# A change to a kernel

A Trainium2 kernel in raw Bass. Each change is traced through the code before it is run; then its result is given, and at the end why.

## The inputs

From the reference program:

~~~python
D_MODEL = 1024
BATCH = 1
SEQ = 512
DEPTH = 2
N_MIXERS = 2
N_A = (DEPTH + 1) // 2
N_B = DEPTH // 2
HG_EXPAND = 128
HG_HEADS = D_MODEL // 128
HG_FDIM = HG_HEADS * HG_EXPAND
HG_VDIM = D_MODEL // HG_HEADS
HG_CHUNK = 64
FOX_HEAD_DIM = 64
FOX_HEADS = D_MODEL // FOX_HEAD_DIM
FOX_BLOCK = 128
D_FF = 4 * D_MODEL
N_MOD = 6
EPS = 1e-6
kernel_name = "hybrid_hgrn2_fox_adaln_block"
_drawn_inputs = setup_inputs
def setup_inputs(seed: int = 0) -> dict:
    key = jax.random.key(seed)
    ks = jax.random.split(key, 20)
    D, F = D_MODEL, HG_FDIM
    nrm = jax.random.normal
    return {
        "x": nrm(ks[0], (BATCH, SEQ, D), jnp.float32),
        "c": nrm(ks[1], (BATCH, D), jnp.float32),
        "w_mod": nrm(ks[2], (DEPTH, D, N_MOD * D), jnp.float32) * (0.5 * D ** -0.5),
        "b_mod": nrm(ks[3], (DEPTH, N_MOD * D), jnp.float32) * 0.02,
        "norm1_w": 1.0 + 0.05 * nrm(ks[4], (DEPTH, D), jnp.float32),
        "norm2_w": 1.0 + 0.05 * nrm(ks[5], (DEPTH, D), jnp.float32),
        "hg_w_in": nrm(ks[6], (N_A, D, 2 * F + 2 * D), jnp.float32) * D ** -0.5,
        "hg_w_out": nrm(ks[7], (N_A, D, D), jnp.float32) * D ** -0.5,
        "hg_lb": 0.5 * nrm(ks[8], (DEPTH + 1, F), jnp.float32),
        "hg_gn_w": 1.0 + 0.05 * nrm(ks[9], (N_A, HG_VDIM), jnp.float32),
        "fox_w_in": nrm(ks[10], (N_B, D, 4 * D + FOX_HEADS), jnp.float32) * D ** -0.5,
        "fox_b_f": jax.random.uniform(ks[11], (N_B, FOX_HEADS), jnp.float32, 1.0, 4.0),
        "fox_qn_w": 1.0 + 0.05 * nrm(ks[12], (N_B, FOX_HEAD_DIM), jnp.float32),
        "fox_kn_w": 1.0 + 0.05 * nrm(ks[13], (N_B, FOX_HEAD_DIM), jnp.float32),
        "fox_w_out": nrm(ks[14], (N_B, D, D), jnp.float32) * D ** -0.5,
        "mlp_w1": nrm(ks[15], (DEPTH, D, D_FF), jnp.float32) * D ** -0.5,
        "mlp_w2": nrm(ks[16], (DEPTH, D_FF, D), jnp.float32) * D_FF ** -0.5,
        "final_w": 1.0 + 0.05 * nrm(ks[17], (D,), jnp.float32),
    }
def setup_inputs(seed=0):
    import zlib
    import numpy as np
    out = dict(_drawn_inputs(seed))
    spreads = {}
    factors = {'norm1_w': 3.949,
     'hg_lb': 8.0,
     'hg_gn_w': 4.854,
     'fox_qn_w': 21.494,
     'fox_kn_w': 8.0,
     'norm2_w': 4.5}
    for name, (base, spread) in spreads.items():
        noise = np.random.default_rng([zlib.crc32(name.encode()), seed]).standard_normal(out[name].shape)
        drawn = base * np.exp(spread * noise) if base else spread * noise
        out[name] = __import__('jax').numpy.asarray(drawn.astype(out[name].dtype))
    for name, factor in factors.items():
        out[name] = (out[name] * factor).astype(out[name].dtype)
    return out
~~~

## The kernel

This version passes the check below. Parts that the changes do not touch are left out, as marked.

~~~python
import numpy as np
import concourse.bass as bass
import concourse.mybir as mybir
from concourse.alu_op_type import AluOpType as ALU
from contextlib import ExitStack
F32 = mybir.dt.float32
F32R = mybir.dt.float32r
BF16 = mybir.dt.bfloat16
U8 = mybir.dt.uint8
ACT = mybir.ActivationFunctionType
AX = mybir.AxisListType
P = 128
T = 512
TT = T // P
D = 1024
KT = D // P
EPS = 1e-6
HEADS = 16
DH = 64
# ... lines 20 to 24 left out
HALF = FF // 2 // P
Q_IN, Q_OUT, Q_MLP = 0, 8, 10
LAYER_QUADS = 26
QUADS = 2 * LAYER_QUADS
C_N1, C_N2, C_FIN, C_LB, C_GN, C_QN, C_KN, C_BF, C_BMOD = 0, 16, 32, 40, 64, 65, 66, 67, 68
C_C = C_BMOD + 96
C_ALL = C_C + 8
# ... lines 32 to 38 stand in the diff
        def sem(name):
            return keep.enter_context(nc.semaphore(name))
        def sb(name, shape, dt, ctx=keep):
            return ctx.enter_context(nc.sbuf_tensor(name, shape, dt))
        x = sb("x", [P, KT, T], F32)
        raw = sb("raw", [P, 4, D], F32)
        whi = sb("whi", [P, 4, D], F32R)
        wlo = sb("wlo", [P, 4, D], F32R)
        par = sb("par", [P, C_ALL], F32)
        mod = sb("mod", [P, 96], F32)
        gain = sb("gain", [P, 4 * KT], F32)
# ... lines 50 to 56 stand in the diff
        causal = sb("causal", [P, P], BF16)
        mhalf = sb("mhalf", [P, 32], F32)
        ssq = sb("ssq", [P, 64], F32)
        rst = sb("rst", [P, 64], F32)
        den = sb("den", [P, 64], F32)
        meand = sb("meand", [P, 2], F32)
        scr = [sb(f"scr{i}", [P, T], F32) for i in range(2)]
        sqb = sb("sqb", [P, T], F32)
        acc = sb("acc", [P, T], F32)
        layer0 = ExitStack()
        mring = sb("mring", [P, 2, D], F32, layer0)
        cb = sb("cb", [P, D], F32, layer0)
# ... lines 69 to 72 left out
        h0 = [sb(n, [P, KT, T], F32R, hg) for n in ("h0hi", "h0lo")]
        head0 = ExitStack()
        modf = sb("modf", [P, 2 * KT, D], F32, head0)
        xn = sb("xn", [P, KT, T], F32, head0)
        head0.close()
        hq, hk, hf = (sb(n, [P, 2 * GH, T], F32, hg) for n in ("hq", "hk", "hf"))
        hv = sb("hv", [P, TT, T], F32, hg)
        hgate = sb("hgate", [P, GH, T], F32, hg)
        adiag = sb("adiag", [P, GH, T], F32, hg)
        y0 = [sb(n, [P, KT, T], F32R, hg) for n in ("y0hi", "y0lo")]
        hg.close()
        mlp0 = ExitStack()
        h1 = [sb(n, [P, KT, T], F32R, mlp0) for n in ("h1hi", "h1lo")]
        a0 = [sb(n, [P, HALF, T], F32R, mlp0) for n in ("a0hi", "a0lo")]
# ... lines 87 to 91 left out
        h2 = [sb(n, [P, KT, T], F32R, fox) for n in ("h2hi", "h2lo")]
        qkt = [sb(n, [P, TT, GW], F32, fox) for n in ("qt", "kt")]
        qk_hi = [sb(n, [P, 2, T], F32R, fox) for n in ("qhi", "khi")]
        qk_lo = [sb(n, [P, 2, T], F32R, fox) for n in ("qlo", "klo")]
        vt = sb("vt", [P, TT, 2 * GW], F32, fox)
        gs = sb("gs", [P, 2, T], F32, fox)
        ot = sb("ot", [P, TT, GW], F32, fox)
        prob = sb("prob", [P, 2, T], F32, fox)
        pT = sb("pT", [P, 2, T], F32, fox)
        fb = sb("fb", [P, 2 * FH, T], F32, fox)
        y1 = [sb(n, [P, KT, T], F32R, fox) for n in ("y1hi", "y1lo")]
        fox.close()
        mlp1 = ExitStack()
        a1 = [sb(n, [P, HALF, T], F32R, mlp1) for n in ("a1hi", "a1lo")]
# ... lines 106 to 112 stand in the diff
        x_in = [sem(f"x_in{i}") for i in range(4)]
        par_in, wf_in = sem("par_in"), sem("wf_in")
        modf_in = [sem(f"modf_in{i}") for i in range(2 * KT)]
        mod_in = [sem(f"mod_in{i}") for i in range(2)]
        mod_used = sem("mod_used")
        mod_set = sem("mod_set")
        consts = sem("consts")
# ... lines 120 to 126 stand in the diff
        ac = sem("ac")
        lb_mx, lb_ex = sem("lb_mx"), sem("lb_ex")
        x_sq, x_upd = sem("x_sq"), sem("x_upd")
# ... lines 130 to 136 stand in the diff
        lvl, sel, qup, kup, kread = (sem(n) for n in ("lvl", "sel", "qup", "kup", "kread"))
        off, o_pe, o_ev = (sem(n) for n in ("off", "o_pe", "o_ev"))
        g_sum, g_var, g_rst, g_bc = (sem(n) for n in ("g_sum", "g_var", "g_rst", "g_bc"))
        hgo = sem("hgo")
        y_t, y_hi, y_lo = (sem(n) for n in ("y_t", "y_hi", "y_lo"))
        ff_r, ff_sq, ff_hi, ff_lo = (sem(n) for n in ("ff_r", "ff_sq", "ff_hi", "ff_lo"))
        f_w, f_wl, f_pe, f_ln, f_out, f_dram = (
# ... lines 144 to 155 left out
        TH = T // 2
        NORM0_BANKS = ps[2:4]
# ... lines 158 to 160 left out
        ADD_AT = {1: 0, 2: 9, 3: 16, 4: 25}
        SUMS_BANK = {1: (0, 6), 2: (2, 3), 3: (0, 6), 4: (2, 3)}
        SPREAD_BANK = {1: (4, 5), 2: (2, 3), 3: (4, 5), 4: (2, 3)}
# ... lines 164 to 175 left out
        def t_buf(th, k):
            i = (KT * th + k) % 4
            return scr[i // 2][:, part(i % 2)]
        UNITS = FH * TT
# ... lines 180 to 209 left out
        V, S, G, PE = nc.vector, nc.scalar, nc.gpsimd, nc.tensor
# ... lines 211 to 214 left out
        def cols(t, i):
            return t[:, P * i:P * (i + 1)]
# ... lines 217 to 223 left out
        def _(sp):
            sp.dma_start(par[:, :], params).then_inc(par_in, 16)
            for i in range(4):
                sp.dma_start(x[:, 2 * i:2 * i + 2, :], x_t[:, 2 * i:2 * i + 2, :]).then_inc(x_in[i], 16)
            def first_rows(m):
                sp.dma_start(modf[:, m, :], mod_rows[m]).then_inc(modf_in[m], 16)
# ... lines 230 to 243 left out
            for j in range(4):
                sp.wait_ge(w_lo, j + 1)
                weight(1, j)
                if j < 2:
                    sp.dma_start(mring[:, j, :], mod_rows[16 + j]).then_inc(mod_in[j], 16)
# ... lines 249 to 272 left out
        def _(act):
            def hi_ahead(quad, j):
                act.wait_ge(pe_blk, quad * 4 + j + 1)
                act.wait_ge(raw_in[j], quad * 16 + 32)
                S.activation(whi[:, j, :], raw[:, j, :], ACT.Copy).then_inc(w_hi, 1)
            def upper(n, th, first, end, h, shift):
                for k in range(first, end):
                    act.wait_ge(h_t, h_at(n, th, k))
                    S.activation(h[0][:, k, part(th)], t_buf(th, k), ACT.Identity,
                                 bias=mod[:, shift + k:shift + k + 1]).then_inc(h_hi, 1)
            def square(n, upd, i, add, t, cols_, dst):
                act.wait_ge(x_upd, upd)
                act.wait_ge(x_acc, add)
                S.activation(dst[:, cols_], x[:, t, cols_], ACT.Square).then_inc(x_sq, 1)
            def square_half(n, th, t):
                r, full_ = (0, 4) if from_w_out(n) else (2, 6)
                upd = UPD_AT[r + 3 * (n > 2)] + full_ + (KT - full_) * th + t - full_ + 1
                add = ADD_AT[n] + full_ - 1 + (KT - full_ - 1) * th + t - full_
                square(n, upd, 0, add, t, part(th), sqb)
            act.wait_ge(par_in, 16)
            S.activation(csil[:, :], par[:, C_C:C_C + KT], ACT.Silu).then_inc(cact, 1)
            act.wait_ge(lb_mx, 1)
            S.activation(lbc[:, 24:48], lbc[:, 0:24], ACT.Exp).then_inc(lb_ex, 1)
            for i in range(4):
                act.wait_ge(x_in[i], 16)
# ... lines 298 to 312 stand in the diff
                S.activation(scr[k % 2][:, :], xn[:, k, :], ACT.Identity, scale=gain[:, k:k + 1],
                             bias=mod[:, SH1 + k:SH1 + k + 1]).then_inc(h_32, 1)
                act.wait_ge(h_32, k + 1)
                S.activation(h0[0][:, k, :], scr[k % 2][:, :], ACT.Copy).then_inc(h_hi, 1)
            first_hi(0)
            first_hi(1)
# ... lines 319 to 321 left out
            for k in range(1, KT):
                if k >= SCALES:
                    m = KT + k
                    act.wait_ge(scale_mul, k - SCALES + 1)
                    S.activation(modf[:, m, :], modf[:, m, :], ACT.Copy,
                                 accum_out=mod[:, m:m + 1]).then_inc(scale_sum, 1)
                upper_0(k)
            def hg_dense(s, b):
                n = 6 + 8 * s + b
                g, j = s + 1, b % 2
                at = 2 * (g % 2) + j
# ... lines 333 to 335 left out
                if b < 2:
                    S.activation(hgate[:, j, :], ps[6 + j][:, :], ACT.Silu).then_inc(ev_g, 1)
                elif b < 4:
                    if g >= 2:
                        act.wait_ge(y_t, 2 * (g - 2) + 2)
                    S.activation(hq[:, at, :], ps[4 + j][:, :], ACT.Silu).then_inc(ev_q, 1)
                elif b < 6:
                    S.activation(hf[:, at, :], ps[6 + j][:, :], ACT.Sigmoid)
                    S.activation(hk[:, at, :], ps[6 + j][:, :], ACT.Sigmoid, scale=-1.0).then_inc(ev_f, 1)
                elif b == 7:
                    for i in range(2):
                        S.activation(hv[:, 2 * i:2 * i + 2, GW * (g % 2):GW * (g % 2) + GW],
                                     ps[(4 if g else 2) + i][:, :].rearrange("p (t v) -> p t v", v=GW), ACT.Copy).then_inc(ev_v, 1)
                if s >= 0 or b >= 6:
                    hi_ahead(n // 4, n % 4)
            def hg_core(s, slot):
                p0 = 2 * (s % 2)
                if slot == 9:
                    for j in range(GH):
                        act.wait_ge(lvl, 20 * s + 18 + 2)
                        S.activation(hf[:, p0 + j, :], ps[j][:, :], ACT.Copy)
                        S.activation(hk[:, p0 + j, 256:512], ps[2][:, 256 * j:256 * j + 256], ACT.Copy).then_inc(off, 1)
                elif slot == 10:
                    for j in range(GH):
                        act.wait_ge(o_pe, 2 * s + j + 1)
                        S.activation(hk[:, p0 + j, :], ps[3 - j][:, :], ACT.Square)
                        S.activation(hq[:, p0 + j, :], ps[3 - j][:, :], ACT.Copy).then_inc(o_ev, 1)
                elif slot == 12:
                    for j in range(GH):
                        act.wait_ge(y_t, 2 * s + j + 1)
                        S.activation(y0[0][:, 2 * s + j, :], scr[j][:, :], ACT.Copy).then_inc(y_hi, 1)
# ... lines 367 to 414 left out
            def mlp(layer, a, h, shift):
                base = layer * LAYER_QUADS + Q_MLP
                for half in range(2):
                    with act.Fori(0, 4) as q:
                        for j in range(4):
                            act.wait_ge(pe_blk, (q + base + 8 * half) * 4 + j + 1)
# ... lines 421 to 423 left out
                            S.activation(scr[j % 2][:, :], ps[j][:, :], ACT.Relu).then_inc(ff_r, 1)
                            hi_ahead(q + base + 8 * half, j)
                            act.wait_ge(ff_sq, ff_n + 1)
                            S.activation(tile(a[0], q * 4 + j), scr[j % 2][:, :], ACT.Copy).then_inc(ff_hi, 1)
                    if layer == 0 and half:
                        act.wait_ge(wf_in, 16)
                        S.activation(wfs[0][:, :], wf[:, :], ACT.Copy).then_inc(f_w, 1)
# ... lines 431 to 441 left out
            def fox_evict(s, b):
                n = 4 * L + 6 + 8 * s + b
                g = s + 1
                what, j, bank = dense_of(s, b)
                act.wait_ge(pe_blk, n + 1)
                if what == "g":
                    S.activation(gs[:, j, :], ps[bank + j][:, :], ACT.Copy).then_inc(fx_g, 1)
                elif what in "qk" and j:
                    w = "qk".index(what)
                    for i in range(2):
# ... lines 452 to 457 left out
                        S.activation(qkt[w][:, 2 * i:2 * i + 2, :],
                                     ps[bank + i][:, :].rearrange("p (t v) -> p t v", v=GW),
                                     ACT.Copy).then_inc(fx_q, 1)
                elif what == "v" and j:
                    for i in range(2):
                        S.activation(vt[:, 2 * i:2 * i + 2, GW * (g % 2):GW * (g % 2) + GW],
                                     ps[bank + i][:, :].rearrange("p (t v) -> p t v", v=GW), ACT.Copy).then_inc(fx_v, 1)
# ... lines 465 to 467 left out
            def exponents(s, u):
# ... lines 469 to 472 left out
                S.activation(prob[:, u % 2, 0:n], scr[u % 2][:, 0:n], ACT.Exp, scale=-1.0,
                             bias=small[:, c:c + 1], accum_out=den[:, c:c + 1]).then_inc(s_p, 1)
            def gates(s):
                act.wait_ge(fx_g, 2 * s + 2)
                S.activation(gs[:, :, :], gs[:, :, :], ACT.Sigmoid).then_inc(f_gate, 1)
            def turned_out(s, f, w):
                act.wait_ge(f_tr, turns_done(s, f, w))
                S.activation(qk_hi[w][:, f, :], ps[turn_bank(s, f, w)][:, :], ACT.Copy,
                             scale=(qkw[:, 0:1], par[:, C_KN:C_KN + 1])[w]).then_inc(f_te, 1)
            def y_upper(s):
                for f in range(2):
                    act.wait_ge(fy_t, 2 * s + f + 1)
                    S.activation(y1[0][:, 2 * s + f, :], (acc, sqb)[f][:, :], ACT.Copy).then_inc(fy_hi, 1)
# ... lines 486 to 489 left out
            S.activation(gs[:, 0, :], ps[0][:, :], ACT.Abs, bias=par[:, C_BF:C_BF + 1]).then_inc(ac, 1)
            act.wait_ge(ac, 1)
            S.activation(gs[:, 0, :], gs[:, 0, :], ACT.Exp, scale=-1.0).then_inc(ac, 1)
            act.wait_ge(ac, 2)
            S.activation(gs[:, 0, :], gs[:, 0, :], ACT.Ln, bias=1.0).then_inc(f_ln, 1)
# ... lines 495 to 530 left out
        def _(pool):
# ... lines 532 to 569 left out
            def root(ready, ready_at, n, done, at=0):
                pool.wait_ge(ready, ready_at)
                G.tensor_tensor(rst[:, at:at + n], ssq[:, at:at + n], mhalf[:, 0:n], ALU.pow).then_inc(done, 1)
# ... lines 573 to 580 left out
            pool.wait_ge(cb_in, 2)
            for k in range(SCALES, KT):
                pool.wait_ge(modf_in[KT + k], 16)
                G.tensor_tensor(modf[:, KT + k, :], modf[:, KT + k, :], cb[:, :], ALU.mult).then_inc(scale_mul, 1)
            for s in range(GROUPS):
                p0 = 2 * (s % 2)
                for slot in range(len(ENDS[s])):
                    if 1 <= slot < SPLITS - 1:
                        m = 1 << (slot - 1)
                        shape = [P, T // (2 * m), m]
                        for j in range(GH):
# ... lines 592 to 595 left out
                            G.tensor_tensor(kv[:, :, 0, :], kv[:, :, 0, :], tv[:, :, 1, 0:1].broadcast_to(shape),
                                            ALU.mult).then_inc(kup if last else kread, 1)
                            if not last:
                                pool.wait_ge(kread, 14 * s + 2 * (slot - 1) + j + 1)
                                pool.wait_ge(qup, 18 * s + 2 * slot + j + 1)
                                G.tensor_tensor(tv[:, :, 0, 0], tv[:, :, 0, 0], tv[:, :, 1, 0],
                                                ALU.mult).then_inc(kup, 1)
                    if slot == 11:
                        root(g_var, s + 1, 4 * GH, g_rst)
            def half_root(n, th):
                root(n_var, norm_at(n, th), 2, n_rst, 2 * th)
# ... lines 607 to 617 left out
        def _(pe):
# ... lines 619 to 621 left out
            def product(out, w, k, hh, first, last):
                wh, wl = whi[:, w, P * k:P * k + P], wlo[:, w, P * k:P * k + P]
                PE.matmul(out, wh, hh[0], start=first, stop=False)
                PE.matmul(out, wh, hh[1], start=False, stop=False)
                return PE.matmul(out, wl, hh[0], start=False, stop=last)
            def feature_block(quad, j, bank, h, k0=0, first=True, last=True):
                split(quad, j)
                for k in range(KT):
                    mm = product(ps[bank][:, :], j, k, [h[0][:, k0 + k, :], h[1][:, k0 + k, :]],
                                 first and k == 0, last and k == KT - 1)
                mm.then_inc(pe_blk, 1)
# ... lines 633 to 641 left out
            def spread_c():
                pe.wait_ge(cact, 1)
                for k in range(KT):
                    mm = PE.matmul(cols(ps[k // 4], k % 4), csil[:, k:k + 1].broadcast_to([P, P]), ident[:, :],
                                   start=True, stop=True)
                mm.then_inc(c_bc, 1)
            def norm_0():
# ... lines 649 to 660 stand in the diff
                for t in range(TT):
# ... lines 662 to 676 stand in the diff
                pe.wait_ge(x_sq, squares_at(n, th))
                for i in range(2):
                    PE.matmul(bank[:, i:i + 1], cols(acc, 2 * th + i), meand[:, 0:1], start=i == 0, stop=False,
                              skip_group_check=True)
                for i in range(2):
                    mm = PE.matmul(bank[:, i:i + 1], cols(sqb, 2 * th + i), meand[:, 0:1], start=False, stop=True,
                                   skip_group_check=True)
                mm.then_inc(n_sum, 1)
            def spread(n, th):
                bank = ps[SPREAD_BANK[n][th]]
                pe.wait_ge(n_rst, norm_at(n, th))
                if from_w_out(n) and th == 0:
                    pe.wait_ge(x_upd, UPD_AT[3 * (n > 2)] + 9)
                for i in range(2):
                    mm = PE.matmul(cols(bank, i), rst[:, 2 * th + i:2 * th + i + 1].broadcast_to([P, P]), ident[:, :],
                                   start=True, stop=True)
                mm.then_inc(n_bc, 1)
# ... lines 694 to 703 stand in the diff
                for k in range(4 * half, 4 * half + 4):
                    mm = product(ps[bank][:, :], n % 4, k, [h[0][:, k, :], h[1][:, k, :]], k == 0, k == KT - 1)
                    if between is not None and k == 4 * half + 1:
                        between()
                if half:
                    mm.then_inc(pe_blk, 1)
            def quarter_token(n, quarter, bank, h, between=None):
# ... lines 711 to 713 left out
                for k in (2 * quarter, 2 * quarter + 1):
                    w0 = slice(GW * (k % 4), GW * (k % 4) + GW)
                    for t in range(TT):
                        o = ps[bank + t // 2][:, GW * (t % 2):GW * (t % 2) + GW]
                        hh, hl = cols(h[0][:, k, :], t), cols(h[1][:, k, :], t)
                        PE.matmul(o, hh, whi[:, j, w0], start=k == 0 and t % 2 == 0, stop=False, skip_group_check=True)
                        PE.matmul(o, hl, whi[:, j, w0], start=False, stop=False, skip_group_check=True)
                        mm = PE.matmul(o, hh, wlo[:, j, w0], start=False, stop=k == KT - 1, skip_group_check=True)
# ... lines 722 to 725 left out
            def hg_half(s, i):
                b, half = i // 2, i % 2
                n, g, j = 6 + 8 * s + b, s + 1, b % 2
                if half == 0:
                    if b < 2:
                        pe.wait_ge(ev_f, 2 * s + j + 1)
                    elif b < 4 and g:
                        pe.wait_ge(ev_v, 2 * (g - 1) + 2)
                    elif b in (4, 5) and g:
                        pe.wait_ge(ev_g, 2 * s + j + 1)
                    elif b == 6 and g:
                        pe.wait_ge(ev_q, 2 * g + 2)
                if b < 6:
# ... lines 739 to 745 stand in the diff
                    if k == 0:
                        split(0, j)
# ... lines 748 to 755 stand in the diff
                p0 = 2 * (s % 2)
                for j in range(GH):
                    kk, qq = hk[:, p0 + j, :], hq[:, p0 + j, :]
                    if slot < SPLITS:
                        lv = slot
                        if lv == 0:
# ... lines 762 to 772 left out
                        if lv == 0:
                            for t in range(TT):
                                mm = PE.matmul(cols(ps[j], t), cols(kk, t), cols(qq, t), start=True, stop=True)
                        elif lv == MASKED - 1:
                            m = P // 2
                            for t in range(TT):
                                mm = PE.matmul(ps[j][0:m, P * t + m:P * t + P], kk[:, P * t:P * t + m],
                                               qq[:, P * t + m:P * t + P], start=True, stop=True)
                        elif lv < MASKED - 1:
                            m = 1 << (lv - 1)
                            for t in range(TT):
                                mm = PE.matmul(second_halves(cols(ps[j], t), m), cols(kk, t),
                                               second_halves(cols(qq, t), m), start=True, stop=True)
                        elif lv == 8:
                            PE.matmul(cols(ps[j], 0), cols(kk, 0), cols(qq, 1), start=True, stop=True)
                            mm = PE.matmul(cols(ps[j], 3), cols(kk, 2), cols(qq, 3), start=True, stop=True)
                        else:
                            PE.matmul(ps[j][:, 128:384], cols(kk, 0), qq[:, 256:512], start=True, stop=True)
                            mm = PE.matmul(ps[2][:, 256 * j:256 * j + 256], cols(kk, 1), qq[:, 256:512],
                                           start=True, stop=True)
                        mm.then_inc(lvl, 1)
                    elif slot == 10:
                        pe.wait_ge(off, 2 * s + GH)
                        o, at = ps[3 - j], p0 + j
                        v = [hv[:, t, P * at:P * at + P] for t in range(TT)]
                        f_, k_ = hf[:, at, :], hk[:, at, :]
                        parts = [(0, P, v[0], cols(adiag[:, j, :], 0)), (P, T, v[0], f_[:, 0:384]),
                                 (256, T, v[1], k_[:, 256:512]), (384, T, v[2], f_[:, 384:512])]
                        parts += [(P * t, P * t + P, v[t], cols(adiag[:, j, :], t)) for t in range(1, TT)]
                        for i, (a, b, lhs, rhs) in enumerate(parts):
                            mm = PE.matmul(o[:, a:b], lhs, rhs, start=i == 0, stop=i == len(parts) - 1,
                                           skip_group_check=True)
                        mm.then_inc(o_pe, 1)
                    elif slot == 11:
# ... lines 807 to 850 left out
            def mlp(layer, h, a, n):
                base = layer * LAYER_QUADS + Q_MLP
                for half in range(2):
# ... lines 854 to 870 left out
                    with pe.Fori(first, 4) as q:
                        for j in range(4):
                            pe.wait_ge(ff_r, q * 4 + (32 * layer + 16 * half + j - 3))
                            feature_block(q + base + 8 * half, j, j, h)
                    with pe.Fori(0, 4 - half) as q:
                        for j in range(4):
                            if j % 2 == 0:
                                pe.wait_ge(x_upd, q * 2 + (UPD_AT[3 * layer + 1 + half] + j // 2 - 1))
                            if j < 2:
                                pe.wait_ge(ff_lo, 32 * layer + 16 * half + KT * (j + 1))
# ... lines 881 to 896 left out
            def fox_half(s, i, between=None):
                b, half = i // 2, i % 2
                n, g = 4 * L + 6 + 8 * s + b, s + 1
                what, j, bank = dense_of(s, b)
# ... lines 901 to 919 left out
            def turn(s, f, w):
                bank = ps[turn_bank(s, f, w)]
# ... lines 922 to 937 left out
            def scores(s, pair):
# ... lines 939 to 950 left out
                for b in range(2):
                    PE.matmul(ps[3 * b][:, n - P:n], identb[:, :], causal[:, :],
                              start=False, stop=True, skip_group_check=True).then_inc(s_pe, 1)
# ... lines 954 to 1023 left out
            for s in range(GROUPS):
                for u in range(UNITS):
                    if u % 2 and u + 1 < UNITS:
                        scores(s, (u + 1) // 2)
                    elif u % 2 and s + 1 < GROUPS:
# ... lines 1029 to 1033 left out
                    elif s and u == 0:
# ... lines 1035 to 1056 left out
            sums(4, 1)
            spread(4, 1)
        @block.vector
        def _(dve):
            chain = [0]
            def link(ins):
                chain[0] += 1
                ins.then_inc(dv, 1)
                dve.wait_ge(dv, chain[0])
# ... lines 1066 to 1072 stand in the diff
                                ALU.subtract).then_inc(h_lo, 1)
            def variance(n, th):
                dve.wait_ge(n_sum, norm_at(n, th))
                eps_var(ps[SUMS_BANK[n][th]][:, 0:2], 2, 2 * th).then_inc(n_var, 1)
            def normed_tokens(n, th, first, end, h, shift):
                if first == 0:
                    dve.wait_ge(n_bc, norm_at(n, th))
                for k in range(first, end):
                    if KT * th + k >= 4:
                        dve.wait_ge(h_lo, h_at(n, th, k) - 4)
                    V.scalar_tensor_tensor(out=t_buf(th, k), in0=x[:, k, part(th)],
                                           scalar=gain[:, KT * n + k:KT * n + k + 1],
                                           in1=ps[SPREAD_BANK[n][th]][:, 0:TH], op0=ALU.mult, op1=ALU.mult).then_inc(h_t, 1)
                for k in range(first, end):
                    dve.wait_ge(h_hi, h_at(n, th, k))
                    V.scalar_tensor_tensor(out=h[1][:, k, part(th)], in0=t_buf(th, k),
                                           scalar=mod[:, shift + k:shift + k + 1],
                                           in1=h[0][:, k, part(th)].bitcast(F32), op0=ALU.add,
                                           op1=ALU.subtract).then_inc(h_lo, 1)
            def modulation(mq, j):
# ... lines 1093 to 1096 left out
                V.tensor_tensor_reduce(out=mring[:, s, :], in0=mring[:, s, :], in1=cb[:, :], scale=1.0, scalar=0.0,
                                       op0=ALU.mult, op1=ALU.add, accum_out=dots[:, j:j + 1]).then_inc(mod_used, 1)
                if j == 3:
                    dve.wait_ge(mod_used, mq * 4 + 4)
                    V.tensor_copy(mod[:, bass.ds(mq * 4 + 16, 4)], dots[:, :]).then_inc(mod_set, 1)
# ... lines 1102 to 1106 left out
            def add_bias(lo_, hi_):
                link(V.tensor_tensor(mod[:, lo_:hi_], mod[:, lo_:hi_], par[:, C_BMOD + lo_:C_BMOD + hi_], ALU.add))
            def gains(i, norm_col, scale_col):
                link(V.scalar_tensor_tensor(out=gain[:, KT * i:KT * i + KT], in0=mod[:, scale_col:scale_col + KT],
                                            scalar=1.0, in1=par[:, norm_col:norm_col + KT],
                                            op0=ALU.add, op1=ALU.mult))
# ... lines 1113 to 1116 left out
            lb = [par[:, C_LB + KT * i:C_LB + KT * i + KT] for i in range(3)]
            link(V.tensor_tensor(small[:, 0:8], lb[0], lb[1], ALU.max))
            link(V.tensor_tensor(small[:, 8:16], small[:, 0:8], lb[2], ALU.max))
            for i in range(3):
                ins = V.tensor_tensor(lbc[:, KT * i:KT * i + KT], lb[i], small[:, 8:16], ALU.subtract)
            ins.then_inc(lb_mx, 1)
            V.tensor_scalar(qkw[:, :], par[:, C_QN:C_QN + 1], DH ** -0.5, None, ALU.mult)
            dve.wait_ge(lb_ex, 1)
            link(V.tensor_tensor(small[:, 0:8], lbc[:, 32:40], lbc[:, 40:48], ALU.add))
            link(V.tensor_tensor(small[:, 8:16], small[:, 0:8], lbc[:, 24:32], ALU.add))
            link(V.reciprocal(small[:, 16:24], small[:, 8:16]))
            V.tensor_tensor(lbc[:, 0:8], lbc[:, 24:32], small[:, 16:24], ALU.mult)
            link(V.tensor_tensor(lbc[:, 8:16], small[:, 0:8], small[:, 16:24], ALU.mult))
            V.tensor_scalar(small[:, 24:32], par[:, C_BMOD + SC1:C_BMOD + SC1 + KT], 1.0, None, ALU.add)
            for i in range(4):
                dve.wait_ge(x_in[i], 16)
# ... lines 1133 to 1196 stand in the diff
                    at = 2 * (g % 2) + j
                    dve.wait_ge(ev_f, 2 * g + j + 1)
                    c = 2 * g + j
                    V.tensor_scalar(hf[:, at, :], hf[:, at, :], lbc[:, 8 + c:9 + c], lbc[:, c:c + 1],
                                    ALU.mult, ALU.add)
                    V.tensor_scalar(hk[:, at, :], hk[:, at, :], lbc[:, 8 + c:9 + c], None, ALU.mult).then_inc(kf, 1)
                if s < 0:
                    lower_ahead(n)
                elif n > 6:
# ... lines 1206 to 1209 left out
            def hg_core(s, slot):
                p0 = 2 * (s % 2)
                lv, m = slot, 1 << max(slot - 1, 0)
                for j in range(GH):
                    q, f = hq[:, p0 + j, :], hf[:, p0 + j, :]
                    if slot < SPLITS - 1:
                        dve.wait_ge(lvl, 20 * s + 2 * lv + j + 1)
                        bank = ps[j][:, :].rearrange("p (t q) -> p t q", q=P)
                        ad = adiag[:, j, :].rearrange("p (t q) -> p t q", q=P)
                        if lv == 0:
                            V.tensor_tensor(q, q, f, ALU.mult).then_inc(qup, 1)
                            V.tensor_tensor(ad, bank, ident[:, :].unsqueeze(1).broadcast_to([P, TT, P]),
                                            ALU.mult).then_inc(sel, 1)
# ... lines 1223 to 1225 left out
                        V.tensor_tensor(qv[:, :, 1, :], qv[:, :, 1, :],
                                        tv[:, :, 0, 0:1].broadcast_to([P, T // (2 * m), m]), ALU.mult).then_inc(qup, 1)
                        if lv < MASKED:
                            nb = P // (2 * m)
                            mask = second_halves(masks[:, lv, :], m).unsqueeze(1).broadcast_to([P, TT, nb, m])
# ... lines 1231 to 1233 left out
                    elif slot == 10:
                        dve.wait_ge(o_ev, 2 * s + j + 1)
                        dve.wait_ge(ev_g, 2 * s + j + 1)
                        V.tensor_tensor(hgate[:, j, :], hgate[:, j, :], q, ALU.mult).then_inc(hgo, 1)
# ... lines 1238 to 1240 left out
                elif slot == 12:
                    for j in range(GH):
# ... lines 1243 to 1246 left out
                        V.scalar_tensor_tensor(out=scr[j][:, :], in0=hgate[:, j, :], scalar=par[:, C_GN:C_GN + 1],
                                               in1=ps[1 + 2 * j][:, :], op0=ALU.mult, op1=ALU.mult).then_inc(y_t, 1)
# ... lines 1249 to 1257 left out
            def update(t, bank, cols_, gate):
                V.scalar_tensor_tensor(out=x[:, t, cols_], in0=ps[bank][:, cols_], scalar=mod[:, gate + t:gate + t + 1],
                                       in1=x[:, t, cols_], op0=ALU.mult, op1=ALU.add).then_inc(x_upd, 1)
            def added(square_at, cols_):
                dve.wait_ge(x_sq, square_at)
                V.tensor_tensor(acc[:, cols_], acc[:, cols_], sqb[:, cols_], ALU.add).then_inc(x_acc, 1)
# ... lines 1264 to 1318 left out
            def finished(th):
                dve.wait_ge(n_bc, norm_at(4, th))
                for k in range(KT):
                    V.scalar_tensor_tensor(out=x[:, k, part(th)], in0=x[:, k, part(th)],
                                           scalar=par[:, C_FIN + k:C_FIN + k + 1],
                                           in1=ps[SPREAD_BANK[4][th]][:, 0:TH], op0=ALU.mult, op1=ALU.mult).then_inc(out_t_ready, 1)
            def first_part(q0, gate, start_at):
                with dve.Fori(0, 4) as q:
                    for j in range(0, 4, 2):
                        n = q * 2 + j // 2
                        dve.wait_ge(pe_blk, (q + q0) * 4 + j + 2)
                        V.scalar_tensor_tensor(out=tile(x, n), in0=ps[4 + j // 2][:, :], scalar=col(mod, n + gate),
                                               in1=tile(x, n), op0=ALU.mult, op1=ALU.add).then_inc(x_upd, 1)
# ... lines 1332 to 1343 left out
            def mlp(layer, a, gate, half0, h, shift):
                base = layer * LAYER_QUADS + Q_MLP
                for half in range(2):
                    with dve.Fori(0, 4) as q:
                        for j in range(4):
                            n = q * 4 + (32 * layer + 16 * half + j)
                            dve.wait_ge(ff_r, n + 1)
                            V.tensor_tensor(scr[j % 2][:, :], scr[j % 2][:, :], scr[j % 2][:, :], ALU.mult).then_inc(ff_sq, 1)
# ... lines 1352 to 1368 left out
            def sums(g, w):
                for i in range(2):
                    dve.wait_ge(fx_q, 4 * g + 2 * w + i + 1)
                    V.tensor_reduce(out=ssq[:, 16 * w + 8 * i:16 * w + 8 * i + 8],
                                    in_=(sqb, acc)[i][:, :].rearrange("p (a d) -> p a d", d=DH), axis=AX.X,
                                    op=ALU.add).then_inc(fss, 1)
                    dve.wait_ge(fss, 4 * g + 2 * w + i + 1)
                    at = slice(16 * w + 8 * i, 16 * w + 8 * i + 8)
                    V.tensor_scalar(ssq[:, at], ssq[:, at], 1.0 / DH, EPS, ALU.mult, ALU.add).then_inc(f_var, 1)
            def normed(g, w):
                for i in range(2):
                    dve.wait_ge(f_rst, 4 * g + 2 * w + i + 1)
                    v = qkt[w][:, 2 * i:2 * i + 2, :].rearrange("p t (a d) -> p (t a) d", d=DH)
                    V.tensor_tensor(v, v, rst[:, 16 * w + 8 * i:16 * w + 8 * i + 8].unsqueeze(2).broadcast_to([P, 8, DH]),
                                    ALU.mult).then_inc(f_nrm, 1)
# ... lines 1384 to 1387 left out
            def biased(c):
# ... lines 1389 to 1395 left out
                V.tensor_tensor_reduce(out=scr[b][:, 0:n], in0=ps[3 * b][:, 0:n],
                                       in1=fb[:, FH * (s % 2) + 2 * f + b, 0:n], scale=-1.0, scalar=3e38,
                                       op0=ALU.add, op1=ALU.min, accum_out=small[:, c:c + 1]).then_inc(s_ns, 1)
# ... lines 1399 to 1410 left out
            def heads_out(s, f):
                c = UNITS * s + 2 * TT * f
                over = rst[:, 32 + 8 * f:40 + 8 * f]
                dve.wait_ge(s_pv, c + 2 * TT)
                V.reciprocal(over, den[:, c:c + 2 * TT]).then_inc(s_rd, 1)
# ... lines 1416 to 1418 left out
                for b in range(2):
                    ins = V.tensor_tensor(ot[:, :, P * f + DH * b:P * f + DH * b + DH],
# ... lines 1421 to 1423 left out
                ins.then_inc(s_o, 1)
            def gated(s):
                for f in range(2):
                    dve.wait_ge(ot_tr, 2 * s + f + 1)
                    dve.wait_ge(f_gate, s + 1)
                    V.tensor_tensor((acc, sqb)[f][:, :], ps[2 - f][:, :], gs[:, f, :], ALU.mult).then_inc(fy_t, 1)
# ... lines 1430 to 1440 left out
            V.tensor_tensor_scan(out=gs[:, 1, :], data0=prob[:, 0, :], data1=scr[1][:, :], initial=0.0,
                                 op0=ALU.mult, op1=ALU.add).then_inc(f_out, 1)
# ... lines 1443 to 1452 left out
            for s in range(GROUPS):
                for u in range(UNITS):
# ... lines 1455 to 1469 left out
                    if s + 1 < GROUPS:
                        for w in range(2):
                            if u == 5 + 4 * w:
                                sums(s + 1, w)
# ... lines 1474 to 1488 left out
_INS = ("x_t", "stream", "mod_rows", "w_forget", "params")
def _laid_out(i):
    def feature_block(w, n):
        return w[:, P * n:P * n + P].reshape(KT, P, P).transpose(1, 0, 2).reshape(P, D)
    def token_blocks(w, c0):
        part = w[:, c0:c0 + GW].reshape(2, 4, P, GW).transpose(0, 2, 1, 3)
        return list(part.reshape(2, P, D))
    hg_in, fox_in = i["hg_w_in"][0], i["fox_w_in"][0]
    blocks = []
    for layer in range(2):
        def gate_blocks(g):
            w = (hg_in, fox_in)[layer]
            return [feature_block(w, 24 + 2 * g + j) for j in range(2)]
        for g in range(GROUPS):
            if g and layer == 0:
                blocks += gate_blocks(g - 1)
            if layer == 0:
                for part in (0, 1):
                    blocks += [feature_block(hg_in, 8 * part + 2 * g + j) for j in range(2)]
# ... lines 1508 to 1516 left out
        blocks += [feature_block(w_out, n) for n in range(KT)]
        w1, w2 = i["mlp_w1"][layer], i["mlp_w2"][layer]
        for half in range(2):
            blocks += [feature_block(w1, HALF * half + n) for n in range(HALF)]
            for n in range(KT):
                for s in range(2):
                    k0 = D * (2 * half + s)
# ... lines 1524 to 1531 stand in the diff
        return v.reshape(-1, P).T
    bias = np.zeros((P, 1), np.float32)
    bias[0:HEADS, 0] = i["fox_b_f"][0]
    twice = [np.concatenate([i[n][0], i[n][0]])[:, None] for n in ("fox_qn_w", "fox_kn_w")]
    params = np.concatenate(
        [columns(i["norm1_w"].reshape(-1)), columns(i["norm2_w"].reshape(-1)), columns(i["final_w"]),
         columns(i["hg_lb"].reshape(-1)), i["hg_gn_w"][0][:, None], *twice, bias,
         columns(i["b_mod"].reshape(-1)), columns(i["c"].reshape(-1))], axis=1)
    x_t = np.ascontiguousarray(i["x"][0].T).reshape(KT, P, T).transpose(1, 0, 2)
    return {"x_t": x_t, "stream": stream, "mod_rows": mod_rows,
            "w_forget": feature_block(gate, 0), "params": params}
def kernel(**inputs):
# ... lines 1544 to 1551 left out
    args.append(nc.dram_tensor("out_t", (P, KT, T), F32, kind="ExternalOutput").ap())
# ... lines 1553 to 1555 left out
    return np.ascontiguousarray(got.transpose(2, 1, 0).reshape(1, T, D))
~~~

## The check

Each version is built for the chip and then run in the instruction-level simulator with its race detector on. The run must end, and the outputs must be finite and agree with the reference within bounds. A version can fail by a data race, a semaphore race, a deadlock, NaN or inf, wrong values, a read of memory that it has not written, or a refusal by the build. The simulator fills memory that was never written with NaN and refuses most reads of bytes that still belong to an earlier tile.

## Change 1, to the kernel above

~~~diff
--- before.py
+++ after.py
@@ -32,7 +32,7 @@
 SH1, SC1, G1, SH2, SC2, G2 = (8 * i for i in range(6))
 MASKED = 8
 SPLITS = 10
-SHIFTS, SCALES = 2, 4
+SCALES = 3
 def build(nc, x_t, stream, mod_rows, w_forget, params, out_t):
     keep = ExitStack()
     with keep:
@@ -50,7 +50,6 @@
         small = sb("small", [P, 64], F32)
         dots = sb("dots", [P, 4], F32)
         csil = sb("csil", [P, KT], F32)
-        part_dot = sb("part_dot", [P, KT], F32)
         qkw = sb("qkw", [P, 1], F32)
         ident = sb("ident", [P, P], F32)
         identb = sb("identb", [P, P], BF16)
@@ -106,7 +105,9 @@
         h3 = [sb(n, [P, KT, T], F32R, mlp1) for n in ("h3hi", "h3lo")]
         mlp1.close()
         fscr = nc.dram_tensor("negf", [HEADS, T], F32).ap()
-        ps = [keep.enter_context(nc.psum_tensor(f"bank{i}", [P, T], F32)) for i in range(8)]
+        c_bank = keep.enter_context(nc.psum_tensor("bank01", [P, 2 * T], F32))
+        ps = [c_bank[:, T * i:T * i + T] for i in range(2)]
+        ps += [keep.enter_context(nc.psum_tensor(f"bank{i}", [P, T], F32)) for i in range(2, 8)]
         raw_in = [sem(f"raw_in{i}") for i in range(4)]
         w_hi, w_lo = sem("w_hi"), sem("w_lo")
         pe_blk = sem("pe_blk")
@@ -120,7 +121,6 @@
         masked = sem("masked")
         cact, c_bc, cb_in = sem("cact"), sem("c_bc"), sem("cb_in")
         sq0, add0, sq0_used = sem("sq0"), sem("add0"), sem("sq0_used")
-        mv, mv_used = sem("mv"), sem("mv_used")
         scale_mul, scale_sum = sem("scale_mul"), sem("scale_sum")
         dv = sem("dv")
         gp = sem("gp")
@@ -130,7 +130,7 @@
         x_acc = sem("x_acc")
         pe_half = sem("pe_half")
         n_sum, n_var, n_rst, n_bc = (sem(n) for n in ("n_sum", "n_var", "n_rst", "n_bc"))
-        h_32 = sem("h_32")
+        h_32, x_n, s_g = sem("h_32"), sem("x_n"), sem("s_g")
         h_t, h_hi, h_lo = (sem(n) for n in ("h_t", "h_hi", "h_lo"))
         ev_q, ev_f, ev_v, ev_g = (sem(n) for n in ("ev_q", "ev_f", "ev_v", "ev_g"))
         kf = sem("kf")
@@ -298,15 +298,17 @@
                 if i >= 2:
                     act.wait_ge(add0, i - 1)
                 S.activation(scr[i % 2][:, :], x[:, 2 * i, :], ACT.Square).then_inc(sq0, 1)
-            act.wait_ge(c_bc, 1)
-            for i in range(2):
-                S.activation(cb[:, T * i:T * i + T], ps[i][:, :], ACT.Copy).then_inc(cb_in, 1)
+                if i in (1, 2):
+                    act.wait_ge(c_bc, 1)
+                    S.activation(cb[:, T * (i - 1):T * i], ps[i - 1][:, :], ACT.Copy).then_inc(cb_in, 1)
             def first_hi(j):
                 act.wait_ge(raw_in[j], 16)
                 S.activation(whi[:, j, :], raw[:, j, :], ACT.Copy).then_inc(w_hi, 1)
             def upper_0(k):
                 act.wait_ge(h_t, k + 1)
+                act.wait_ge(x_n, k + 1)
                 if k >= 2:
+                    act.wait_ge(s_g, k - 1)
                     act.wait_ge(h_lo, k - 1)
                 else:
                     act.wait_ge(n_sum, 1)
@@ -649,12 +651,9 @@
                 sums = NORM0_BANKS[0]
                 for i in range(4):
                     pe.wait_ge(add0, i + 1)
-                    if i == 3:
-                        pe.wait_ge(sq0, 4)
-                    for a in ((sqb, acc)[i % 2], scr[1])[:2 if i == 3 else 1]:
-                        for t in range(TT):
-                            mm = PE.matmul(sums[:, t:t + 1], cols(a, t), meand[:, 0:1], start=i == 0 and t == 0,
-                                           stop=i == 3, skip_group_check=True)
+                    for t in range(TT):
+                        mm = PE.matmul(sums[:, t:t + 1], cols((sqb, acc)[i % 2], t), meand[:, 0:1],
+                                       start=i == 0 and t == 0, stop=i == 3, skip_group_check=True)
                     mm.then_inc(sq0_used if i < 3 else n_sum, 1)
             def spread_0():
                 pe.wait_ge(n_rst, 1)
@@ -662,15 +661,6 @@
                     mm = PE.matmul(cols(NORM0_BANKS[1], t), rst[:, t:t + 1].broadcast_to([P, P]), ident[:, :],
                                    start=True, stop=True)
                 mm.then_inc(n_bc, 1)
-            def row_dot(n, m):
-                pe.wait_ge(modf_in[m], 16)
-                pe.wait_ge(n_var, 1)
-                if n:
-                    pe.wait_ge((h_t, mv_used)[n % 2], (n + 1) // 2)
-                for k in range(KT):
-                    mm = PE.matmul(NORM0_BANKS[0][:, 16 + m:17 + m], cols(modf[:, m, :], k), csil[:, k:k + 1],
-                                   start=k == 0, stop=k == KT - 1, skip_group_check=True)
-                mm.then_inc(mv, 1)
             def sums(n, th):
                 bank = ps[SUMS_BANK[n][th]]
                 pe.wait_ge(x_acc, adds_at(n, th))
@@ -694,10 +684,7 @@
             pe.wait_ge(consts, 1)
             spread_c()
             norm_0()
-            row_dot(0, SC1)
             spread_0()
-            row_dot(1, SH1)
-            row_dot(2, SC1 + 1)
             def half_feature(n, half, bank, h, between=None):
                 if half == 0:
                     split(n // 4, n % 4)
@@ -739,7 +726,6 @@
                     half_feature(n, half, (6, 4, 6)[b // 2] + j, h0)
                 else:
                     quarter_token(n, i - 12, 4 if g else 2, h0)
-            later_dots = {(0, 1): (3, SH1 + 1), (0, 2): (4, SC1 + 2), (1, 1): (5, SC1 + 3)}
             for k in range(KT):
                 pe.wait_ge(h_lo, k + 1)
                 for j in range(4):
@@ -748,8 +734,6 @@
                     mm = product(ps[4 + j][:, :], j, k, [h0[0][:, k, :], h0[1][:, k, :]], k == 0, k == KT - 1)
                     if k == KT - 1:
                         mm.then_inc(pe_blk, 1)
-                    if (k, j) in later_dots:
-                        row_dot(*later_dots[k, j])
             for i in range(12, 16):
                 hg_half(-1, i)
             def hg_core(s, slot):
@@ -1066,7 +1050,7 @@
             def eps_var(bank_cols, n, at=0):
                 return V.tensor_scalar(ssq[:, at:at + n], bank_cols, EPS, None, ALU.add)
             def normed_0(k):
-                V.tensor_tensor(xn[:, k, :], x[:, k, :], NORM0_BANKS[1][:, :], ALU.mult)
+                return V.tensor_tensor(xn[:, k, :], x[:, k, :], NORM0_BANKS[1][:, :], ALU.mult)
             def lower_0(k):
                 dve.wait_ge(h_hi, k + 1)
                 V.tensor_tensor(h0[1][:, k, :], scr[k % 2][:, :], h0[0][:, k, :].bitcast(F32),
@@ -1133,64 +1117,43 @@
                 if i >= 2:
                     dve.wait_ge(sq0_used, i - 1)
                 b = (sqb, acc)[i % 2][:, :]
-                ins = V.tensor_tensor(b, x[:, 2 * i + 1, :], x[:, 2 * i + 1, :], ALU.mult)
-                if i < 3:
-                    link(ins)
-                    dve.wait_ge(sq0, i + 1)
-                    ins = V.tensor_tensor(b, b, scr[i % 2][:, :], ALU.add)
-                ins.then_inc(add0, 1)
+                link(V.tensor_tensor(b, x[:, 2 * i + 1, :], x[:, 2 * i + 1, :], ALU.mult))
+                dve.wait_ge(sq0, i + 1)
+                V.tensor_tensor(b, b, scr[i % 2][:, :], ALU.add).then_inc(add0, 1)
             def first_gain(k, total):
                 return V.tensor_scalar(gain[:, k:k + 1], total, small[:, 24 + k:25 + k], par[:, C_N1 + k:C_N1 + k + 1],
                                        ALU.add, ALU.mult)
-            def gain_of_row(n, k):
-                dve.wait_ge(mv, n + 1)
-                return first_gain(k, NORM0_BANKS[0][:, 16 + SC1 + k:17 + SC1 + k]).then_inc(mv_used, 1)
-            def shift_of_row(n, k):
-                dve.wait_ge(mv, n + 1)
-                at = C_BMOD + SH1 + k
-                V.tensor_scalar(mod[:, SH1 + k:SH1 + k + 1], NORM0_BANKS[0][:, 16 + SH1 + k:17 + SH1 + k],
-                                par[:, at:at + 1], None, ALU.add).then_inc(h_t, 1)
-            def shift_dot(k):
-                dve.wait_ge(modf_in[SH1 + k], 16)
-                to = (part_dot[:, k:k + 1], mod[:, SH1 + k:SH1 + k + 1])
-                at = C_BMOD + SH1 + k
-                for i in range(2):
-                    half = modf[:, SH1 + k, T * i:T * i + T]
-                    ins = V.tensor_tensor_reduce(out=half, in0=half, in1=ps[i][:, :], scale=1.0,
-                                                 scalar=(par[:, at:at + 1], to[0])[i], op0=ALU.mult, op1=ALU.add,
-                                                 accum_out=to[i])
-                    if i == 0:
-                        link(ins)
-                return ins
+            def row_dot(m):
+                dve.wait_ge(modf_in[m], 16)
+                return V.tensor_tensor_reduce(out=modf[:, m, :], in0=modf[:, m, :], in1=c_bank[:, :], scale=1.0,
+                                              scalar=par[:, C_BMOD + m:C_BMOD + m + 1] if m < KT else 0.0,
+                                              op0=ALU.mult, op1=ALU.add, accum_out=mod[:, m:m + 1])
+            dve.wait_ge(cb_in, 2)
+            link(row_dot(SC1))
+            first_gain(0, mod[:, SC1:SC1 + 1])
             dve.wait_ge(n_sum, 1)
             eps_var(NORM0_BANKS[0][:, 0:TT], TT).then_inc(n_var, 1)
             lower(0, 0)
-            gain_of_row(0, 0)
+            row_dot(SH1).then_inc(h_t, 1)
+            link(row_dot(SC1 + 1))
+            first_gain(1, mod[:, SC1 + 1:SC1 + 2])
             dve.wait_ge(n_bc, 1)
-            normed_0(0)
-            shift_of_row(1, 0)
-            normed_0(1)
-            lower_0(0)
-            gain_of_row(2, 1)
-            shift_of_row(3, 1)
-            normed_0(2)
-            lower_0(1)
-            gain_of_row(4, 2)
-            dve.wait_ge(c_bc, 1)
-            shift_dot(2).then_inc(h_t, 1)
-            normed_0(3)
-            gain_of_row(5, 3)
-            shift_dot(3).then_inc(h_t, 1)
-            lower_0(2)
-            for k in range(4, KT):
-                normed_0(k)
-                shift_dot(k)
-                lower_0(k - 1)
-                dve.wait_ge(scale_sum, k - SCALES + 1)
-                first_gain(k, mod[:, SC1 + k:SC1 + k + 1]).then_inc(h_t, 1)
+            normed_0(0).then_inc(x_n, 1)
+            for k in range(1, KT):
+                normed_0(k).then_inc(x_n, 1)
+                if k == 1:
+                    lower_0(0)
+                row_dot(SH1 + k).then_inc(h_t, 1)
+                if k > 1:
+                    lower_0(k - 1)
+                if k + 1 < SCALES:
+                    link(row_dot(SC1 + k + 1))
+                    first_gain(k + 1, mod[:, SC1 + k + 1:SC1 + k + 2]).then_inc(s_g, 1)
+                elif k + 1 < KT:
+                    dve.wait_ge(scale_sum, k + 2 - SCALES)
+                    first_gain(k + 1, mod[:, SC1 + k + 1:SC1 + k + 2]).then_inc(s_g, 1)
             lower_0(KT - 1)
             dve.wait_ge(masked, 1)
-            dve.wait_ge(cb_in, 2)
             def hg_dense(s, b):
                 n, g, j = 6 + 8 * s + b, s + 1, b % 2
                 if b in (4, 5):
@@ -1524,8 +1487,6 @@
                     blocks.append(feature_block(w2[k0:k0 + D], n))
     stream = np.stack(blocks)
     mod_rows = np.ascontiguousarray(i["w_mod"].transpose(0, 2, 1)).reshape(2 * 48, P, D)
-    for m in list(range(SHIFTS)) + [KT + k for k in range(SCALES)]:
-        mod_rows[m] = feature_block(i["w_mod"][0], m)
     gate = np.zeros((D, P), np.float32)
     gate[:, 0:HEADS] = fox_in[:, 4 * D:]
     def columns(v):
~~~

### Trace

1. The diff, in its order.
   - `SHIFTS, SCALES = 2, 4` becomes `SCALES = 3`.
   - `part_dot` goes.
   - Banks 0 and 1 become one tensor `c_bank` [P, 1024], with `ps[0]`, `ps[1]` as slices of it.
   - Semaphores `mv`, `mv_used` go; `x_n`, `s_g` arrive.
   - ACT: the copies into `cb` move into the square loop; `upper_0` waits on `x_n` and `s_g`.
   - PE: `norm_0` reads one buffer per trip; `row_dot` and all its calls go.
   - DVE: `normed_0` returns its instruction, the fourth square trip adds like the others, and new `row_dot`s and a new order replace the dots and gains.
   - Host: `mod_rows` is no longer overwritten for six rows.

2. Banks. `c_bank` takes 4 KiB per partition, or two banks, and six more tensors fill the rest: 2 + 6 = 8 banks. `ps[0]` is `c_bank[:, 0:512]`, `ps[1]` is `c_bank[:, 512:1024]`, so each printed matmul output into them stays in one bank. Does a slice of a slice work where `ps[j][:, :].rearrange(...)` once started from a tensor? Slices are access patterns and take further slicing and rearranging; it does. A DVE read of all 1024 columns crosses a bank boundary. The Trainium skill's advanced engine details state that one instruction may read several PSUM banks. `in0` and `out` are in SBUF, `in1` alone in PSUM, and the scalar is an SBUF column or 0.0, so the PSUM input limit holds.

3. Contents of `c_bank`. `spread_c` writes `cols(ps[k // 4], k % 4)` with `csil[:, k:k+1]` broadcast against `ident`, so column 128k+n holds csil[n, k], on all partitions. The host row is `w_mod.transpose(0, 2, 1)` reshaped to 96 × 128 × 1024: partition p of row m holds feature 128m+p over all 1024 inputs. The dot therefore gives the wanted value. The removed `feature_block` overwrite suited only the PE dots, which are gone. Rows 0–7 add `par[C_BMOD + m]` as the initial value; rows 8 and up start from 0.0, and `small[:, 24+k]` already carries bias plus one. Each bias enters once.

4. ACT square loop. i=0: square into scr[0]. i=1: square into scr[1], wait `c_bc` 1, copy bank 0 to cb[0:512]. i=2: wait `add0` 1, square, copy bank 1 to cb[512:1024]. i=3: wait `add0` 2, square. Could the earlier `c_bc` wait close a cycle? PE gives `c_bc` after `consts` and `cact`; `cact` is the first ACT instruction, and `spread_c` comes before `norm_0`. The producer of `consts` is in left-out Pool lines; no printed line ties it to the squares. `cb_in` still reaches 2.

5. Squares on DVE and PE. i=3: DVE waits `sq0_used` 2, so PE has finished with acc from i=1, multiplies into acc, links, waits `sq0` 4, adds scr[1], and raises `add0` to 4. PE then reads acc alone. All eight feature squares are covered: four odd ones from DVE, four even ones from ACT. The removed `sq0` wait on PE belonged to its direct scr[1] read, also removed. `start` only at i=0, t=0 clears bank 2's bits; later columns overwrite once and accumulate afterwards.

6. Bank sharing. DVE waits `cb_in` 2 before its first `row_dot`, so both ACT reads and the PE spread are complete. Who writes banks 0 and 1 next? Printed first projections use 4–7 and then 2–3; `hg_core` comes later. The projections wait for `h_lo` up to 8, whose last increment stands behind `row_dot(7)` on DVE, so the reads are over. Bank 2 is read by `eps_var` before `n_var`, and PE no longer writes there in the head.

7. Scalar visibility on DVE. `link(row_dot(SC1))` waits before `first_gain(0, ...)` reads mod[8]. Rows 9 and 10 are linked likewise. Rows 11–15 come from ACT's `accum_out`, and DVE waits `scale_sum` k+2−3 before gain k+1: k=2 needs 1 (row 11), k=6 needs 5 (row 15). Pool and ACT both cover range(3, 8), five rows each, so the counts agree. No engine besides DVE handles rows 8, 9, 10.

8. `upper_0` values. k=0 needs `h_t` 1, `x_n` 1, `n_sum` 1; gain 0 was issued before both DVE signals. k=1 needs `h_t` 2 and `x_n` 2. Gain 1 carries no increment: is it covered? It is issued before `normed_0(0)` and `normed_0(1)`, and the Trainium skill describes the Vector queue as strict FIFO. An engine-attached increment from a later Vector instruction follows it, and `x_n` 2 is such an increment. k=2 needs `s_g` 1, raised by gain 2 itself; k=7 needs 6, the sixth increment, from gain 7. `h_lo` k−1 frees scr[k%2] after `lower_0(k-2)`; k=0,1 get that through `n_sum`, which needs all four adds.

9. Deadlock by hand. DVE trip k=1: `x_n` 2, then `lower_0(0)` waits `h_hi` 1; `upper_0(0)` already has `h_t` 1 and `x_n` 1. Then `h_t` 2 and `s_g` 1. Trip k=2: `x_n` 3, `h_t` 3, `lower_0(1)` needs `upper_0(1)`, satisfied. DVE then waits `scale_sum` 1, which ACT gives after `upper_0(2)`; that one has `h_t` 3, `x_n` 3, `s_g` 1, `h_lo` 1. Trip k=6: DVE waits `scale_sum` 5 behind `upper_0(6)`, needing `s_g` 5 and `h_lo` 5, both made in trip 5. Trip k=7: no gain; `lower_0(6)`, then `lower_0(7)` with `h_hi` 8. Totals of `h_t`, `h_hi` and `h_lo` are 8 each, as before.

10. Is `w_lo` now late for SP? DVE waits `modf_in[8]` before `lower(0, 0)`. The SP lines that issue the rows are partly left out; the printed `w_lo` loop already issues `mring` rows after them. Nothing printed places row 8 behind `w_lo`.

11. Reused memory. With GH=2, `hq` and its successors overlay `modf` and part of `xn`. Their writers follow `pe_blk`, which follows `h_lo` 8, after every `modf` and `xn` reader. The Pool multiplies precede the ACT sums that DVE awaited. `cb` for later modulation keeps its `cb_in` wait, only earlier.

12. Weighing. No fault was followed to a failure. The riskiest new access is the 1024-column DVE read of banks 0 and 1, closed by `dve.wait_ge(cb_in, 2)` in front and the `h_lo` chain behind; next is the uncounted write of gain 1, closed by `act.wait_ge(x_n, k + 1)`. The remaining doubt is in unseen SP and Pool order. The forecast is a pass.

Verdict before the run: it passes the check (chance of passing: 85 in 100).

### Result

The version passed the check.

## Why change 1 passed

A near version failed with a data race:

~~~text
PsumBankConflict: PSUM bank conflict (core 0): DVE READ(bank01) and the earlier Activation READ(bank01) both use PSUM bank 0, partitions 0-31, and nothing orders them: the earlier instruction is Activation instruction #7 and engine DVE is only synchronized with Activation instructions through #6.
Prior Instruction I-406 : ACT Activation wait:S[c_bc]>=1 out=[dt.float32@cb_set:[[1024, 128], [1, 512]]] in=[dt.float32@bank01_set:[[1024, 128], [1, 512]], 0, 1, 0] func=ActivationFunctionType.Copy  update:S[cb_in]++1
[cut]
~~~

From that version to this one:

~~~diff
--- before.py
+++ after.py
@@ -299,7 +299,7 @@
                     act.wait_ge(add0, i - 1)
                 S.activation(scr[i % 2][:, :], x[:, 2 * i, :], ACT.Square).then_inc(sq0, 1)
-            act.wait_ge(c_bc, 1)
-            for i in range(2):
-                S.activation(cb[:, T * i:T * i + T], ps[i][:, :], ACT.Copy).then_inc(cb_in, 1)
+                if i in (1, 2):
+                    act.wait_ge(c_bc, 1)
+                    S.activation(cb[:, T * (i - 1):T * i], ps[i - 1][:, :], ACT.Copy).then_inc(cb_in, 1)
             def first_hi(j):
                 act.wait_ge(raw_in[j], 16)
@@ -1129,5 +1129,5 @@
                                               scalar=par[:, C_BMOD + m:C_BMOD + m + 1] if m < KT else 0.0,
                                               op0=ALU.mult, op1=ALU.add, accum_out=mod[:, m:m + 1])
-            dve.wait_ge(c_bc, 1)
+            dve.wait_ge(cb_in, 2)
             link(row_dot(SC1))
             first_gain(0, mod[:, SC1:SC1 + 1])
@@ -1155,5 +1155,4 @@
             lower_0(KT - 1)
             dve.wait_ge(masked, 1)
-            dve.wait_ge(cb_in, 2)
             def hg_dense(s, b):
                 n, g, j = 6 + 8 * s + b, s + 1, b % 2
~~~

The riskiest new access is `row_dot`, a DVE read of both PSUM banks through `in1=c_bank[:, :]`, while ACT copies the same banks into `cb`. What keeps it right is `dve.wait_ge(cb_in, 2)` before `link(row_dot(SC1))`: each copy raises `cb_in` on completion, so both ACT reads have finished.

The near version had `dve.wait_ge(c_bc, 1)` there, which proves only that PE wrote the banks. Its `cb_in` wait stood after `lower_0(KT - 1)`, behind every dot. The message names the earlier access, I-406, the copy of bank 0. It is Activation #7 after Silu, Exp and four squares. DVE was ordered only through #6, the fourth square, by `sq0`. The DVE reader is cut off; it is likely `row_dot(SC1)`.

The deciding rule is in the message and in the Trainium skill's PSUM page: two engines may not use one bank and quadrant at once, two reads included. That page measured error 1004 and wrong data for such reads, so the near version can do harm on a chip.

The kernel before the change also read these banks behind `c_bc` in `shift_dot`. There `lower_0(0)` came first, and its `h_hi` wait is met by an ACT instruction issued after both copies on a strict FIFO queue.

The trace in hindsight. The forecast was right. Step 6 decided it: `cb_in` 2 before the first dot means that both copies are complete, although the step does not say that two reads of a bank already conflict. The recount agrees: five `scale_sum` increments, six for `s_g`, eight each for `h_t` and `x_n`. Steps 4, 10 and 11 leaned on left-out lines for `consts`, the SP order and the evictions that overwrite `modf`. The pass settles the first two in the simulator: no deadlock came from the earlier `c_bc` wait or from `modf_in[8]`. It also shows no race in the reused memory.

To carry over. When a change makes a second engine read a PSUM bank that another engine is copying out, check that it waits for the copy's completion and not only for the write, since two reads of one bank and quadrant already conflict.
